# A change to a kernel

A Trainium2 kernel in raw Bass. Each change is traced through the code before it is run; then its result is given, and at the end why.

## The inputs

From the reference program:

~~~python
D_MODEL = 2048
BATCH = 1
SEQ = 256
DEPTH = 2
DEC_BATCH = 8
DEC_SEQ = 1
PAST_LEN = 2048
PAGE_SIZE = 128
RW_HD = 64
RW_W = D_MODEL // 4
RW_HEADS = RW_W // RW_HD
RW_LORA_W = 64
RW_LORA_A = 64
RW_LORA_V = 32
RW_LORA_G = 128
RW_P = 3 * RW_W + RW_LORA_W + RW_LORA_A + RW_LORA_G
RW_GN_EPS = 64e-5
RET_V = 128
RET_QK = 64
RET_W = 3 * D_MODEL // 8
RET_HEADS = RET_W // RET_V
RET_P = 2 * RET_HEADS * RET_QK + 2 * RET_W
ML_V = 128
ML_QK = 64
ML_W = D_MODEL - RW_W - RET_W
ML_HEADS = ML_W // ML_V
ML_P = 2 * ML_HEADS * ML_QK + 2 * ML_W + 2 * ML_HEADS
ML_GATE_CAP = 15.0
MIX_W = RW_W + RET_W + ML_W
P_TOTAL = RW_P + RET_P + ML_P
D_FF = ((8 * D_MODEL + 3 * 256 - 1) // (3 * 256)) * 256
CHUNK = 128
ROPE_BASE = 10000.0
LN_EPS = 1e-5
NORM_EPS = 1e-6
ALPHA = (2 * DEPTH) ** 0.25
BETA = (8 * DEPTH) ** -0.25
kernel_name = 'hymba_rwkv7_retnet_mlstm_step'
~~~

The reference program's inputs, by name, type and shape:

~~~text
x_prompt: float32 [1, 256, 2048]
x_sample: float32 [8, 1, 2048]
state_rw_shift: float32 [2, 8, 2048]
state_rw_wkv: float32 [2, 8, 8, 64, 64]
state_ret: float32 [2, 8, 6, 64, 128]
state_ml_c: float32 [2, 8, 6, 64, 128]
state_ml_n: float32 [2, 8, 6, 64]
state_ml_m: float32 [2, 8, 6]
ln0_g: float32 [2048]
ln0_b: float32 [2048]
w_in: float32 [2, 2048, 6412]
rw_mu: float32 [2, 1792]
rw_w0: float32 [2, 512]
rw_w2: float32 [2, 64, 512]
rw_a0: float32 [2, 512]
rw_a2: float32 [2, 64, 512]
rw_g2: float32 [2, 128, 512]
rw_kk: float32 [2, 512]
rw_ka: float32 [2, 512]
rw_rk: float32 [2, 512]
rw_lnx_g: float32 [2, 512]
rw_lnx_b: float32 [2, 512]
rw_v0: float32 [1, 512]
rw_v1: float32 [1, 2048, 32]
rw_vmu: float32 [1, 32]
rw_v2: float32 [1, 32, 512]
ml_ib: float32 [2, 6]
ml_fb: float32 [2, 6]
ml_norm: float32 [2, 768]
w_out: float32 [2, 2048, 2048]
ln1_g: float32 [2, 2048]
ln1_b: float32 [2, 2048]
w_gate: float32 [2, 2048, 5632]
w_up: float32 [2, 2048, 5632]
w_down: float32 [2, 5632, 2048]
ln2_g: float32 [2, 2048]
ln2_b: float32 [2, 2048]
~~~

## The kernel

This version passes the check below. Parts that the changes do not touch are left out, as marked.

~~~python
import numpy as np
import concourse.bass as bass
from concourse import mybir
F32 = mybir.dt.float32
F32R = mybir.dt.float32r
ALU = mybir.AluOpType
ACT = mybir.ActivationFunctionType
AX = mybir.AxisListType
D = 2048
SEQ, NS = 256, 8
T = SEQ + NS
TW = T + NS
DEPTH = 2
KB = D // 128
CH = 128
NCH = SEQ // CH
RW_W, RW_HEADS, RW_HD = 512, 8, 64
RW_BLK = RW_W // 128
RW_P = 3 * RW_W + 64 + 64 + 128
RW_PB = RW_P // 128
AH, AP_, AV = 6, 3, 128
P_TOTAL = 6412
PAST = 2048
# ... lines 24 to 29 left out
GC = 512
RING = 4
# ... lines 32 to 38 left out
GROUP_SLABS = KB // 2
TAIL = 12
IN_ORDER = (3, 4, 5, 6, 7, 0, 1, 2, TAIL, 8, 9, 10, 11)
IN_GROUPS = len(IN_ORDER)
OPEN, RET_FILL = 2, 5
RW_FILL = IN_GROUPS - OPEN - RET_FILL
# ... lines 45 to 49 left out
def constants():
# ... lines 51 to 53 left out
    half = (p // 64 == q // 64)
    swap = (q == (p ^ 32))
# ... lines 56 to 59 left out
    first = ((p // 2 == q // 2) & (p < q))
    levels = [((p // (2 * n) == q // (2 * n)) & (p % (2 * n) >= n) & (q % (2 * n) < n)) for n in (1, 2, 4, 8, 16, 32, 64)]
    masks = np.concatenate([strict, incl, first, incl, neg] + levels, 1).astype(f)
    inv = (f(10000.0) ** (-np.arange(32, dtype=f) / f(32))).astype(f)
    pos = np.concatenate([np.arange(SEQ), np.full(NS, PAST)]).astype(f)
# ... lines 65 to 92 left out
def build(nc, a, o):
    mm, tr = nc.tensor.matmul, nc.tensor.transpose
# ... lines 95 to 101 left out
    xh = put("x_hi", [128, KB, TW], F32R)
    xl = put("x_lo", [128, KB, TW], F32R)
    raw = put("w_raw", [128, RING, 2, GC])
    wh = put("w_hi", [128, RING, 2, GC], F32R)
    wl = put("w_lo", [128, RING, 2, GC], F32R)
    vfirst = put("v_first", [128, RW_BLK, T])
# ... lines 108 to 120 left out
    ident, halves, swap, ones = (base[:, i, :] for i in range(4))
# ... lines 122 to 125 left out
    BLK, BLW = T * 4, TW * 4
    O_H, O_L = 0, KB * BLK
    P_RET = 2 * KB * BLK
    P_RW = P_RET + 18 * BLW
    Z = P_RW + 14 * BLW
    P_X = Z + 8192 + 6144 + 1024
    P_T = P_X + 8 * BLK
    P_I = P_T + 8 * BLK
    P_END = P_I + 16 * BLK + 1600
    oh = at("o_hi", O_H, [128, KB, T], F32R)
    ol = at("o_lo", O_L, [128, KB, T], F32R)
    pret = at("p_ret", P_RET, [128, 18, T])
    px = at("p_rw", P_RW, [128, RW_PB, TW])
    mx = at("rw_kk_a", P_X, [128, 8, T])
    gate = at("rw_gate", P_T, [128, 4, T])
    bonus = at("rw_bonus", P_T + 4 * BLK, [128, 4, T])
# ... lines 142 to 179 left out
    tok = at("rw_tok", Z + 8192, [128, 3, RW_W])
# ... lines 181 to 219 left out
    rows = at("m_rows", B0 + 27840, [AH, 6, T])
# ... lines 221 to 230 left out
    ps = nc.alloc_psum_tensor("psum", [128, 8, 512], F32)
# ... lines 232 to 237 left out
    S = Names()
    raw_loaded = [nc.alloc_semaphore(f"raw_loaded{i}") for i in range(RING)]
    tail_loaded = [nc.alloc_semaphore(f"tail_loaded{i}") for i in range(RING)]
    class Own:
        def __init__(self, eng, sem):
            self.eng, self.sem, self.n = eng, sem, 0
# ... lines 244 to 267 left out
    def pairs(ap):
# ... lines 269 to 273 left out
    def slab0(l, part):
        n = l * LAYER_SLABS
        for name, slabs in (('in', IN_GROUPS * 8), ('out', 32), ('up', 16 * FF_GROUPS),
                            ('down', 4 * DOWN_SLABS)):
            if name == part:
                return n
            n += slabs
    def group0(l, part):
        n = 1 + l * LAYER_GROUPS
        for name, groups in (('in', OPEN), ('out', 4), ('up', 2 * FF_GROUPS), ('down', 4)):
            if name == part:
                return n
            n += groups
    def width(pos):
        return 3 if pos < IN_GROUPS and IN_ORDER[pos] == TAIL else 4
    def freed(l, pos):
        return l * sum(width(p) for p in range(OPEN, IN_GROUPS + 4)) + sum(width(p) for p in range(OPEN, pos + 1))
# ... lines 291 to 332 stand in the diff
            if self.i < self.goal:
                self.one(self.i)
                self.i += 1
        def to(self, name):
            self.goal = self.goals[name]
            while self.i < self.goal:
                self.step()
            following = self.names.index(name) + 1
            if following < len(self.names):
                self.goal = self.goals[self.names[following]]
    block = nc.Block()
    with block:
        @block.sync
        def _(sp):
# ... lines 347 to 350 left out
            def load(s, j, src, k0, c0):
                free(s)
                sp.dma_start(raw[:, j % RING, :, :], src[:, k0:k0 + 2, ds(c0, GC)]).then_inc(raw_loaded[j % RING], 16)
            sp.wait_ge(S.start_loaded, 48)
            for l in range(DEPTH):
                win = a['w_in'][l].rearrange("(k p) n -> p k n", p=128)
                v1 = a['rw_v1'][l - 1].rearrange("(k p) n -> p k n", p=128) if l else None
# ... lines 358 to 362 left out
                for i in range(8 * IN_GROUPS):
                    s, group, k = slab0(l, 'in') + i, IN_ORDER[i // 8], 2 * (i % 8)
                    if group == TAIL:
# ... lines 366 to 369 left out
                        if l:
                            sp.dma_start(rj[:, :, 320:352], v1[:, k:k + 2, :]).then_inc(tail_loaded[s % RING], 16)
# ... lines 372 to 397 left out
                        sp.dma_start(o['p_ret'][l, 0].rearrange("(p e) k v -> (e k) p v", e=2), st[:, 1, :, :]).then_inc(S.ret_stored, 16)
                    if i == 53:
# ... lines 400 to 406 stand in the diff
                        sp.dma_start(srw[:, i - first, :, :], rwi[i - first]).then_inc(S.rw_sample_loaded, 16)
                    if i == 103:
# ... lines 409 to 411 left out
                s = slab0(l, 'out')
                for part in ((2, 3, 4, 0, 1), (5, 6, 7)):
                    for g in range(4):
                        for j in part:
# ... lines 416 to 425 left out
                            if i == 28:
                                sp.wait_ge(S.a_done, 2 * l + 2)
# ... lines 428 to 462 left out
            sp.wait_ge(S.shift_stored, 32 * DEPTH)
            sp.wait_ge(S.rw_stored, 16 * 5 * DEPTH)
            sp.wait_ge(S.ret_stored, 16 * 4 * DEPTH)
            sp.wait_ge(S.ml_stored, 16 * 10 * DEPTH)
        @block.tensor
        def _(pe):
            def product(s, j, g, k0, last_k, bh, bl, nt, blocks=4, ready=None, setat=None):
                pe.wait_ge(S.lo_ready, s + 1)
                if k0 == 0 and g is not None:
                    pe.wait_ge(S.evacuated, g - 1)
                if setat is None:
                    setat = 4 * ((j // ((last_k + 1) // 2)) % 2)
                if ready is not None:
                    pe.wait_ge(S.x_ready, ready + (k0 // 4 + 2 if k0 else 1))
                for k in (k0, k0 + 1):
                    for n in range(blocks):
                        w0 = wh[:, j % RING, k - k0, 128 * n:128 * n + 128]
                        w1 = wl[:, j % RING, k - k0, 128 * n:128 * n + 128]
# ... lines 481 to 484 left out
                last.then_inc(S.slab_used, 1)
            def groups(s0, g0, bodies, kblocks, bh, bl, nt, ready=None, hidden=None):
                slabs = kblocks // 2
# ... lines 488 to 493 left out
            def kblock(s, half, k, bank0, bh, bl, first, last_k, blocks=4, nt=T):
                if not half:
                    pe.wait_ge(S.lo_ready, s + 1)
                for n in range(blocks):
                    w0 = wh[:, s % RING, half, 128 * n:128 * n + 128]
                    w1 = wl[:, s % RING, half, 128 * n:128 * n + 128]
                    out = ps[:, bank0 + n, 0:nt]
                    mm(out, w1, bh[:, k, 0:nt], start=(k == first), stop=False)
                    mm(out, w0, bl[:, k, 0:nt], start=False, stop=False)
# ... lines 503 to 556 stand in the diff
                last.then_inc(sem, 1)
            def turn_layer(l, bank, c0):
                pe.wait_ge(S.prm_loaded, 16 * (13 * (l + 1) + l))
# ... lines 560 to 562 left out
                for b in range(KB):
# ... lines 564 to 593 left out
            def attention(l, ml, n, bg):
                src = pml if ml else pret
# ... lines 596 to 598 left out
                for c in range(NCH):
                    bg.to(f'turn{c}')
                    if c:
# ... lines 602 to 607 stand in the diff
                        last = tr(ps[:, 5 + h // 4, 128 * (h % 4):128 * (h % 4) + 128],
                                  vT(h)[:, CH * c:CH * c + CH], ident)
                    last.then_inc(S.a_turned, 1)
                bg.to('score')
# ... lines 612 to 651 left out
                for p in range(AP_):
# ... lines 653 to 655 left out
                    elif ml or p > 1:
                        pe.wait_ge(S.a_pair_done, n * AP_ + (p if ml else 1))
# ... lines 658 to 685 left out
                bg.to('spread1')
# ... lines 687 to 690 left out
                bg.to('end')
            for l in range(DEPTH):
                pe.wait_ge(S.layer_taken, l + 1)
# ... lines 694 to 700 stand in the diff
                to_rows(lambda b: rows9[:, b, :], KB, 1 + NS, 4, S.shift_turned)
                bg.to('swap')
                pe.wait_ge(S.shift_rows, l + 1)
                pe.wait_ge(S.ret_in, l + 1)
                for b in range(4):
                    last = mm(ps[:, 4 + b, 0:T], swap, pret[:, b, 0:T], start=True, stop=True)
                last.then_inc(S.ret_swapped, 1)
                bg.to('swap1')
                pe.wait_ge(S.ret_swap_taken, l + 1)
                for b in range(4, 6):
# ... lines 711 to 717 stand in the diff
                pe.wait_ge(S.lora_loaded, 48 + 80 * l)
                def four(lhs, rhs):
# ... lines 720 to 722 left out
                four(lambda c: lora[0:64, 0, c], px[0:64, 12, 0:T]).then_inc(S.rw_wa, 1)
                bg.to('a')
                pe.wait_ge(S.rw_wa_taken, 2 * l + 1)
                four(lambda c: lora[64:128, 0, c], px[64:128, 12, 0:T]).then_inc(S.rw_wa, 1)
                bg.to('g')
                pe.wait_ge(S.rw_wa_taken, 2 * l + 2)
                four(lambda c: lora[:, 1, c], px[:, 13, 0:T]).then_inc(S.rw_g, 1)
# ... lines 730 to 750 left out
                last.then_inc(S.rw_bonus_sum, 1)
                for c in range(NCH):
# ... lines 753 to 762 left out
                    for q in range(2):
# ... lines 764 to 766 left out
                        for what, lhs0 in ((0, 18), (1, 4)):
                            if q:
                                pe.wait_ge(S.rw_pairs_taken, 4 * n + 1 + what)
                            for e in range(4):
# ... lines 771 to 773 left out
                                at_ = 256 * (e // 2)
# ... lines 775 to 865 left out
                bg.to('gnss')
# ... lines 867 to 870 left out
                bg.to('gnsp')
                pe.wait_ge(S.rw_gn_inv, l + 1)
                for b in range(4):
# ... lines 874 to 880 stand in the diff
                    tr(ps[:, 7, 8 * c:8 * c + AH], rows[:, 0, CH * c:CH * c + CH], ident[0:AH, 0:AH])
                bg.to('spread_m')
                pe.wait_ge(S.m_rows_m, l + 1)
                for h in range(AH):
                    last = mm(ps[:, 4 + h // 2, SEQ * (h % 2):SEQ * (h % 2) + SEQ], sel[0:AH, h, :], rows[:, 3, 0:SEQ],
                              start=True, stop=True)
                last.then_inc(S.m_spread, 1)
                bg.to('spread_e')
# ... lines 889 to 897 left out
                pe.wait_ge(S.a_done, 2 * l + 2)
                for g in range(4):
                    s = slab0(l, 'out') + OUT_A + 3 * g
                    if g == 1:
                        pe.wait_ge(S.bank_free, freed(l, IN_GROUPS + 3))
                    if g > 1:
                        pe.wait_ge(S.evacuated, group0(l, 'out') + g - 1)
# ... lines 905 to 909 left out
                for j in range(16):
                    product(s + j, j, g + j // 8, 2 * (j % 8), KB - 1, xh, xl, T)
                    if l + 1 < DEPTH and j == 11:
                        pe.wait_ge(S.evacuated, g + 1)
# ... lines 914 to 917 left out
            pe.wait_ge(S.x_ready, 10 * DEPTH + 5)
# ... lines 919 to 923 left out
        def _(act):
            own = Own(act, S.act_steps)
            A = nc.scalar.activation
            def hi4(s0):
                for j in range(RING):
                    act.wait_ge(raw_loaded[j], s0 * 4 + 16)
                    if not (isinstance(s0, int) and s0 < RING):
                        act.wait_ge(S.slab_used, s0 + (j - RING + 1))
                    A(wh[:, j, :, :], raw[:, j, :, :], ACT.Copy).then_inc(S.hi_ready, 1)
# ... lines 933 to 935 left out
            def hi1(s, turn=None):
                if turn is not None:
                    act.wait_ge(tail_loaded[s % RING], turn)
                act.wait_ge(raw_loaded[s % RING], 16 * (s // RING + 1))
                act.wait_ge(S.slab_used, s - RING + 1)
                A(wh[:, s % RING, :, :], raw[:, s % RING, :, :], ACT.Copy).then_inc(S.hi_ready, 1)
# ... lines 942 to 946 left out
            def behind(l, pos, plan_):
                def one(i):
                    at_, group = pos + i // 8, IN_ORDER[pos + i // 8]
                    for n in range(width(at_) if i % 8 == 7 else 0):
                        if n < width(at_) - 1:
                            act.wait_ge(S.bank_done, finished(l, at_, n))
                        else:
                            act.wait_ge(S.slab_used, slab0(l, 'in') + 8 * pos + i + 1)
                        if group < 3:
                            A(px[:, 4 * group + n, :], ps[:, n, 0:TW], ACT.Copy).then_inc(S.bank_free, 1)
                        elif group < 8:
                            A(pret[:, 4 * group - 14 + n, :], ps[:, n, 0:T], ACT.Copy).then_inc(S.bank_free, 1)
                        elif group == TAIL:
                            A(ptail[:, n, :], ps[:, n, 0:TW], ACT.Copy).then_inc(S.bank_free, 1)
                        else:
                            if group == 8 and n == 0:
# ... lines 963 to 969 stand in the diff
            act.dma_start(x_tok[0:NS, 2, :], a['x_sample'][:, 0, :]).then_inc(S.x_loaded, 16)
            act.dma_start(x_tok[:, 0:2, D // 2:D], xp[:, :, D // 2:D]).then_inc(S.start_loaded, 16)
# ... lines 972 to 978 left out
            def norm_parts(n, gam_, bet_, last=False, ahead=None):
# ... lines 980 to 985 left out
                for i, (b0, b1) in enumerate(PIECES):
# ... lines 987 to 992 left out
                    else:
                        own(ins)
                        A(xh[:, b0:b1, 0:T], Rp, ACT.Copy).then_inc(S.x_hi_ready, 1)
# ... lines 996 to 998 left out
            def attention(l, ml, n, bg):
                for c in range(NCH):
# ... lines 1001 to 1004 left out
                    A(vtok[:, c, 512:768], ps[:, 6, 0:256], ACT.Copy).then_inc(S.a_tok, 1)
# ... lines 1006 to 1008 left out
                A(kst[:, :, :].rearrange("p a k -> p (a k)"), ps[0:AH * NS, 4, 0:128 * AP_], ACT.Copy).then_inc(S.a_kv_ready, 1)
# ... lines 1010 to 1012 left out
                if ml:
                    A(sq[:, :, :], ay[:, :, :], ACT.Square).then_inc(S.a_squares, 1)
                    own(A(mdn[:, :], ps[0:AH, 6, 0:T], ACT.Abs))
                    act.sem_inc(S.m_absden, 1)
# ... lines 1017 to 1021 left out
                    A(sq[:, :, :], ay[:, :, :], ACT.Square).then_inc(S.a_squares, 1)
                    act.wait_ge(S.a_sumsq, n + 1)
                    A(ln_s[0:AH, :], ps[0:AH, 7, 0:T], ACT.Sqrt, bias=eps[0:AH, 1:2], scale=1.0 / AV).then_inc(S.a_std, 1)
# ... lines 1025 to 1033 stand in the diff
                if not ml:
                    act.wait_ge(S.shift_stored, 32 * (l + 1))
                A(oh[:, a0:a0 + AH, :], ay[:, :, :], ACT.Copy).then_inc(S.a_out_hi, 1)
                bg.to('end')
# ... lines 1038 to 1041 left out
            for q in (1, 3):
                act.wait_ge(S.x_turned, q + 1)
                A(R[:, 4 * q:4 * q + 4, :], ps[:, 4:8, 0:T], ACT.Copy).then_inc(S.x_taken_odd, 1)
            hi4(0)
            norm_parts(0, lambda b: prm0[:, b:b + 1], lambda b: prm0[:, 16 + b:17 + b], ahead=0)
            for l in range(DEPTH):
                hi_in(l, RING + 2)
                hi_in(l, RING + 3)
                his(slab0(l, 'in') + 2 * RING, 8 * OPEN - RING)
# ... lines 1051 to 1064 stand in the diff
                for b in range(4):
                    last = A(lw[:, b, :], ps[:, 4 + b, 0:T], ACT.Sigmoid, bias=col(l, 'rw_w0', b))
# ... lines 1067 to 1074 left out
                A(gate[:, :, :], ps[:, 4:8, 0:T], ACT.Copy).then_inc(S.rw_g_taken, 1)
# ... lines 1076 to 1093 left out
                if l:
                    bg.to('v')
                    act.wait_ge(S.rw_v, l)
                    for b in range(4):
# ... lines 1098 to 1106 stand in the diff
                    act.wait_ge(S.rw_turned, n + 1)
# ... lines 1108 to 1113 stand in the diff
                        bg.to(f'x{c}.{lev}')
                        for q in range(2):
                            m = 12 * n + 2 * lev + q
                            hs = slice(4 * q, 4 * q + 4)
                            act.wait_ge(S.rw_x, m + 1)
                            last = A(xm[:, hs, :], ps[:, 4 + q, 0:2 * CH].rearrange("p (h i) -> p h i", i=CH // 2), ACT.Copy)
                            if lev:
                                last = A(tm[:, hs, :], ps[:, 6 + q, :].rearrange("p (h i) -> p h i", i=CH), ACT.Copy)
# ... lines 1122 to 1125 left out
                    A(pairs(wsb[:, :].rearrange("p (h v) -> p h v", v=64)), halves_of(6, 64, RW_HEADS), ACT.Copy).then_inc(S.rw_w_kept, 1)
                    bg.to(f'u{c}')
                    act.wait_ge(S.rw_u, n + 1)
                    A(usb[:, :], ps[:, 4, :], ACT.Copy, scale=-1.0).then_inc(S.rw_u_kept, 1)
# ... lines 1130 to 1136 left out
                  scale=1.0 / RW_HD).then_inc(S.rw_gn_std, 1)
                bg.to('gnsp')
# ... lines 1139 to 1151 stand in the diff
                A(rows[:, 1, :], rows[:, 1, :], ACT.Exp)
                A(rows[:, 4, :], rows[:, 4, :], ACT.Exp)
                A(men[:, :], rows[:, 2, :], ACT.Exp, scale=-1.0).then_inc(S.m_rows_e, 1)
# ... lines 1155 to 1163 left out
                with act.Fori(0, FF_GROUPS) as it:
# ... lines 1165 to 1167 left out
                    act.wait_ge(S.slab_used, s + 4)
# ... lines 1169 to 1177 left out
            for t in range(2):
                act.wait_ge(S.y_turned, t + 1)
                A(y_tok[:, t, :].rearrange("p (a b) -> p a b", a=4), ps[:, 4 * t:4 * t + 4, :], ACT.Copy).then_inc(S.y_rows, 1)
            act.wait_ge(S.y_turned, 3)
            A(y_tok[0:NS, 2, :].rearrange("p (a b) -> p a b", a=4), ps[0:NS, 0:4, :], ACT.Copy).then_inc(S.y_rows, 1)
        @block.vector
        def _(dve):
# ... lines 1185 to 1190 left out
            dve.sem_inc(S.evacuated, 1)
            dve.sem_inc(S.gated, 1)
            def lo4(s0, slots=range(RING)):
                for j in slots:
                    dve.wait_ge(S.hi_ready, s0 + (j + 1))
                    TT(wl[:, j, :, :], raw[:, j, :, :], wh[:, j, :, :].bitcast(F32), ALU.subtract).then_inc(S.lo_ready, 1)
            def lo1(s):
                dve.wait_ge(S.hi_ready, s + 1)
                TT(wl[:, s % RING, :, :], raw[:, s % RING, :, :], wh[:, s % RING, :, :].bitcast(F32),
                   ALU.subtract).then_inc(S.lo_ready, 1)
            def out_part(l, i):
                s0, g0 = slab0(l, 'out'), group0(l, 'out')
                if i < OUT_A and i % 5 == 4:
                    q = i // 5
                    qs_ = slice(4 * q, 4 * q + 4)
                    for n in range(4):
                        if n < 3:
                            dve.wait_ge(S.bank_done, finished(l, IN_GROUPS + q, n))
                        else:
                            dve.wait_ge(S.slab_used, s0 + i + 1)
                        STT(R1[q][:, n, :], xh[:, 4 * q + n, 0:T].bitcast(F32), ALPHA, ps[:, n, 0:T],
                            ALU.mult, ALU.add).then_inc(S.bank_free, 1)
                    dve.wait_ge(S.bank_free, freed(l, IN_GROUPS + q))
                    own(STT(R1[q][:, :, :], xl[:, qs_, 0:T].bitcast(F32), ALPHA, R1[q][:, :, :], ALU.mult, ALU.add))
                if i >= OUT_A and (i - OUT_A) % 3 == 2:
                    q = (i - OUT_A) // 3
                    dve.wait_ge(S.slab_used, s0 + i + 1)
                    b0 = 4 * ((q + 1) % 2)
                    TT(R1[q][:, :, :], R1[q][:, :, :], ps[:, b0:b0 + 4, 0:T], ALU.add).then_inc(S.evacuated, 1)
                    dve.wait_ge(S.evacuated, g0 + q + 1)
                    if q == 1:
                        own(TT(gu[:, :, :], R1[0][:, :, :], R1[1][:, :, :], ALU.add))
                    if q > 1:
                        own(TT(gu[:, :, :], gu[:, :, :], R1[q][:, :, :], ALU.add))
                lo1(s0 + RING + i)
            def mix(l, b0, n, i):
                p, d = px[:, b0:b0 + n, :], diff[:, 0:n, :]
                if i == 0:
                    own(TT(d[:, :, 1:SEQ], p[:, :, 0:SEQ - 1], p[:, :, 1:SEQ], ALU.subtract))
                if i == 1:
                    own(TS(d[:, :, 0:1], p[:, :, 0:1], -1.0, None, ALU.mult))
                if i == 2:
                    own(TT(d[:, :, SEQ:T], p[:, :, T:TW], p[:, :, SEQ:T], ALU.subtract))
                if i == 3:
                    own(TT(d, d, over(cols(l, 'rw_mu', RW_PB)[:, b0:b0 + n], T), ALU.mult))
                if i == 4:
                    own(TT(p[:, :, 0:T], p[:, :, 0:T], d, ALU.add))
            def behind_ret(l):
                r0 = 8 * IN_ORDER.index(0) - 8 * OPEN + 9
                def one(i):
                    if i == r0:
                        dve.wait_ge(S.bank_free, freed(l, IN_ORDER.index(0)))
# ... lines 1243 to 1249 stand in the diff
                own(STT(Rb, xl[:, blk:blk + 4, 0:T].bitcast(F32), ALPHA, Rb, ALU.mult, ALU.add))
            def residual_group(used, blk, set_, g):
                Rb = R[:, blk:blk + 4, :]
                dve.wait_ge(S.slab_used, used)
                TT(Rb, Rb, ps[:, set_:set_ + 4, 0:T], ALU.add).then_inc(S.evacuated, 1)
                dve.wait_ge(S.evacuated, g)
                own(TT(gu[:, :, :], gu[:, :, :], Rb, ALU.add))
            def take_layer(l, bank, c0):
# ... lines 1258 to 1262 left out
                TT(xl[:, :, T:TW], sh, xh[:, :, T:TW].bitcast(F32), ALU.subtract).then_inc(S.layer_taken, 1)
            def norm(n, last=False, first=None, ahead=None):
# ... lines 1265 to 1280 left out
                def low(i):
                    b0, b1 = PIECES[i]
                    dve.wait_ge(S.x_hi_ready, 5 * n + i + 1)
                    TT(xl[:, b0:b1, 0:T], piece(n, i), xh[:, b0:b1, 0:T].bitcast(F32), ALU.subtract).then_inc(S.x_ready, 1)
# ... lines 1285 to 1295 left out
                def then(ins):
                    own(ins)
                    bg.step()
# ... lines 1299 to 1397 left out
            for l in range(DEPTH):
                dve.wait_ge(S.x_ready, 10 * l + 5)
                TT(rows9[:, :, :], xh[:, :, SEQ - 1:T].bitcast(F32), xl[:, :, SEQ - 1:T].bitcast(F32), ALU.add).then_inc(S.shift_cols, 1)
                dve.wait_ge(S.layer_taken, l + 1)
                own(TS(ka1[:, :], cols(l, 'rw_ka', 4), -1.0, 1.0, ALU.mult, ALU.add))
                s0, g0 = slab0(l, 'in'), group0(l, 'in')
                for g in range(OPEN):
                    for i in range(8):
                        if i == 7:
                            dve.wait_ge(S.slab_used, s0 + 8 * g + 8)
                            if g == 0:
                                v.tensor_copy(px[:, 12:14, :], ps[:, 0:2, 0:TW])
                                v.tensor_copy(pret[:, 0:2, :], ps[:, 2:4, 0:T]).then_inc(S.evacuated, 1)
                            else:
                                v.tensor_copy(pret[:, 2:6, :], ps[:, 4:8, 0:T]).then_inc(S.evacuated, 1)
                            dve.wait_ge(S.evacuated, g0 + g + 1)
# ... lines 1414 to 1417 left out
                        if g and i == 5:
                            dve.sem_inc(S.rw_mix, 1)
# ... lines 1420 to 1434 left out
                for dst, b0, t0 in ((qs, 0, AH), (kw, AP_, AH + AP_)):
                    for c in range(NCH):
                        cs = slice(CH * c, CH * c + CH)
# ... lines 1438 to 1444 stand in the diff
                    mix(l, 4, 4, i)
                for name in ('in', 'a', 'g'):
                    bg.to(name)
                dve.wait_ge(S.rw_wa_taken, 2 * l + 2)
                TT(mx[:, 0:4, :], px[:, 4:8, 0:T], over(cols(l, 'rw_kk', 4), T), ALU.mult).then_inc(S.rw_kk_raw, 1)
# ... lines 1450 to 1463 left out
                bg.to('kks')
                dve.wait_ge(S.rw_kk_spread, l + 1)
                then(TT(mx[:, 0:4, :], mx[:, 0:4, :], ps[:, 4:8, 0:T], ALU.mult))
                dve.wait_ge(S.rw_ka_done, l + 1)
                then(TT(px[:, 4:8, 0:T], px[:, 4:8, 0:T], tmp[:, :, :], ALU.mult))
# ... lines 1469 to 1478 stand in the diff
                    dve.wait_ge(S.bank_free, freed(l, IN_ORDER.index(TAIL)))
                    own(TT(diff[r, 0, 1:SEQ], ptail[r, 2, 0:SEQ - 1], ptail[r, 2, 1:SEQ], ALU.subtract))
                    own(TS(diff[r, 0, 0:1], ptail[r, 2, 0:1], -1.0, None, ALU.mult))
                    own(TT(diff[r, 0, SEQ:T], ptail[r, 2, T:TW], ptail[r, 2, SEQ:T], ALU.subtract))
                    STT(ptail[r, 2, 0:T], diff[r, 0, :], vmu[r, :], ptail[r, 2, 0:T], ALU.mult, ALU.add).then_inc(S.rw_v_in, 1)
                    dve.wait_ge(S.rw_v_first, 1)
                    dve.wait_ge(S.rw_v_in, l)
                    own(TT(diff[:, :, :], vfirst[:, :, :], px[:, 8:12, 0:T], ALU.subtract))
# ... lines 1487 to 1498 stand in the diff
                then(TT(px[:, 0:4, 0:SEQ], px[:, 0:4, 0:SEQ], ep[:, :, 0:SEQ], ALU.mult))
                kkv = mx[:, 0:4, 0:SEQ].rearrange("p b (c i) -> p b c i", i=CH)
# ... lines 1501 to 1506 stand in the diff
                    n = NCH * l + c
                    bg.to(f'tok{c}')
                    for q in range(2):
                        bg.to(f'more{c}' if q else f'pairs{c}')
# ... lines 1511 to 1514 left out
                        TT(pairs(qb[:, hs, :]), pv_[:, :, :, CH:2 * CH], each2(masks[:, 3, :], 2), ALU.mult).then_inc(S.rw_pairs_taken, 1)
# ... lines 1516 to 1526 left out
                    for lev in range(6):
                        bg.to(f'x{c}.{lev}')
                        for q in range(2 if lev < 5 else 0):
                            hs = slice(4 * q, 4 * q + 4)
                            dve.wait_ge(S.rw_x, 12 * n + 2 * lev + q + 1)
                            TT(lmk[:, hs, :], lm[:, hs, :], each(masks[:, 7 + lev, :], 4), ALU.mult)
                        bg.to(f'y{c}.{lev}')
                        for q in range(2):
# ... lines 1535 to 1539 left out
                            TT(y, y, yx, ALU.subtract).then_inc(S.rw_masked if lev < 5 else S.rw_inverted, 1)
# ... lines 1541 to 1563 left out
                spread = ps[:, 4:8, :].rearrange("p a (b v) -> p a b v", v=64)
                TT(s1t[:, :, :, :], spread, sam(18), ALU.mult).then_inc(S.rw_sample_taken, 1)
# ... lines 1566 to 1590 left out
                for b in range(4):
                    last = STT(yt[:, b, :], yt[:, b, :], col(l, 'rw_lnx_g', b), bonus[:, b, :], ALU.mult, ALU.add)
                own(last)
                TT(yt[:, :, :], yt[:, :, :], gate[:, :, :], ALU.mult).then_inc(S.rw_out, 1)
                dve.wait_ge(S.rw_out_hi, l + 1)
                TT(ol[:, 0:4, :], yt[:, :, :], oh[:, 0:4, :].bitcast(F32), ALU.subtract).then_inc(S.rw_done, 1)
# ... lines 1597 to 1603 stand in the diff
                own(v.tensor_copy(rows[:, 0, :], ptail[0:AH, 2, 0:T]))
                v.tensor_copy(rows[:, 1, :], ptail[32:32 + AH, 2, 0:T]).then_inc(S.m_gates_in, 1)
                own(TS(pml[:, AP_:2 * AP_, 0:T], pml[:, AP_:2 * AP_, 0:T], 0.125, None, ALU.mult))
                dve.wait_ge(S.m_logf, l + 1)
                for c in range(NCH):
                    cs = slice(CH * c, CH * c + CH)
                    own(v.tensor_tensor_scan(rows[:, 2, cs], ones[0:AH, :], rows[:, 1, cs], 0.0, ALU.mult, ALU.add))
                own(v.tensor_copy(rows[:, 2, SEQ:T], rows[:, 1, SEQ:T]))
                STT(rows[:, 0, :], rows[:, 0, :], CAP, rows[:, 2, :], ALU.mult, ALU.subtract).then_inc(S.m_rows_c, 1)
# ... lines 1613 to 1623 left out
                TT(rows[:, 3, SEQ:T], rows[:, 0, SEQ:T], rows[:, 4, SEQ:T], ALU.max).then_inc(S.m_rows_m, 1)
# ... lines 1625 to 1632 left out
                TT(rows[:, 4, :], rows[:, 4, :], rows[:, 3, :], ALU.subtract).then_inc(S.m_rows_x, 1)
# ... lines 1634 to 1724 left out
~~~

## The check

Each version is built for the chip and then run in the instruction-level simulator with its race detector on. The run must end, and the outputs must be finite and agree with the reference within bounds. A version can fail by a data race, a semaphore race, a deadlock, NaN or inf, wrong values, a read of memory that it has not written, or a refusal by the build. The simulator fills memory that was never written with NaN and refuses most reads of bytes that still belong to an earlier tile.

## Change 1, to the kernel above

~~~diff
--- before.py
+++ after.py
@@ -291,42 +291,47 @@
     def finished(l, pos, n):
         before = l * sum(width(p) - 1 for p in range(OPEN, IN_GROUPS + 4)) + sum(width(p) - 1 for p in range(OPEN, pos))
         return before + n + 1
-    def plan(steps, blocks):
+    def plan(steps, tiles):
         at_, out = 0, {}
         for name, n in steps:
-            at_ = min(at_ + n, blocks)
+            at_ = min(at_ + n, tiles)
             out[name] = at_
-        out['end'] = blocks
+        out['end'] = tiles
         return out
-    ret_steps = [('shift', 1), ('swap', 6), ('swap1', 6), ('turn0', 20), ('turn1', 2), ('score', 2), ('num0', 2), ('num1', 5),
-                 ('vt', 4), ('v0', 4), ('v1', 3), ('v2', 2), ('sy', 3), ('sumsq', 3), ('spread', 6), ('spread1', 4)]
-    def chunk_steps(c, before, x, y, after):
-        levels = [(f'{what}{c}.{lev}', n[lev]) for lev in range(6) for what, n in (('x', x), ('y', y))]
-        return [(f'{name}{c}', n) for name, n in zip(('tok', 'pairs', 'more', 'l'), before)] + levels + \
-               [(f'{name}{c}', n) for name, n in zip(('w', 'u', 'out'), after)]
+    def slab_of(pos, slabs, tile):
+        slab = 0
+        while tile >= 2 * slabs * width(pos):
+            tile, slab, pos = tile - 2 * slabs * width(pos), slab + slabs, pos + 1
+        return slab + tile // (2 * width(pos))
+    def chunk_steps(c, tok):
+        levels = [(f'{what}{c}.{lev}', n if lev else 6) for lev in range(6) for what, n in (('x', 2), ('y', 3))]
+        return [(f'tok{c}', tok), (f'pairs{c}', 5), (f'more{c}', 6), (f'l{c}', 4)] + levels + \
+               [(f'w{c}', 3), (f'u{c}', 3), (f'out{c}', 3)]
+    ret_steps = [('shift', 5), ('swap', 6), ('swap1', 5), ('turn0', 116), ('turn1', 5), ('score', 5), ('num0', 4), ('num1', 5),
+                 ('vt', 14), ('v0', 8), ('v1', 4), ('v2', 4), ('sy', 4), ('sumsq', 6), ('spread', 9), ('spread1', 5)]
+    rw_last = [('sa', 25), ('sv', 7), ('sy', 16), ('gn', 4), ('gnss', 7), ('gnsp', 8)]
     rw_steps = [
-        [('in', 3), ('a', 2), ('g', 2), ('kk', 5), ('kks', 2), ('bonus', 4)] +
-        chunk_steps(0, (4, 1, 1, 1), (1,) * 6, (1,) * 6, (2, 2, 2)) +
-        chunk_steps(1, (3, 1, 1, 1), (1,) * 6, (1,) * 6, (2, 2, 2)) +
-        [('sa', 4), ('sv', 4), ('sy', 4), ('gn', 3), ('gnss', 4), ('gnsp', 4)],
-        [('in', 3), ('a', 2), ('g', 2), ('kk', 5), ('kks', 2), ('v', 19), ('bonus', 2)] +
-        chunk_steps(0, (3, 1, 1, 1), (1,) * 6, (0, 1, 0, 1, 0, 0), (1, 1, 2)) +
-        chunk_steps(1, (2, 1, 1, 1), (1,) * 6, (0, 1, 0, 1, 0, 0), (1, 1, 2)) +
-        [('sa', 3), ('sv', 3), ('sy', 4), ('gn', 3), ('gnss', 4), ('gnsp', 3)]]
-    ml_steps = [('rows', 9), ('spread_m', 4), ('spread_e', 2), ('turn0', 2), ('turn1', 1), ('score', 1), ('num0', 2),
-                ('num1', 2), ('vt', 1), ('v0', 2), ('v1', 1), ('v2', 1), ('sy', 1), ('sumsq', 1), ('spread', 2),
-                ('spread1', 1)]
+        [('in', 0), ('a', 7), ('g', 7), ('kk', 11), ('kks', 9), ('bonus', 15)] +
+        chunk_steps(0, 34) + chunk_steps(1, 10) + rw_last,
+        [('in', 0), ('a', 7), ('g', 7), ('kk', 11), ('kks', 9), ('v', 80), ('bonus', 6)] +
+        chunk_steps(0, 24) + chunk_steps(1, 10) + rw_last]
+    ml_steps = [('rows', 70), ('spread_m', 12), ('spread_e', 4), ('turn0', 8), ('turn1', 4), ('score', 4), ('num0', 3),
+                ('num1', 4), ('vt', 9), ('v0', 9), ('v1', 3), ('v2', 3), ('sy', 3), ('sumsq', 5), ('spread', 8), ('spread1', 4)]
     OUT_A = 20
-    ml_plan = plan(ml_steps, 2 * OUT_A)
-    ret_plan = plan(ret_steps, 16 * RET_FILL)
-    rw_plan = [plan(rw_steps[l], 16 * RW_FILL) for l in range(DEPTH)]
+    RET_POS, RW_POS, OUT_POS = OPEN, OPEN + RET_FILL, IN_GROUPS
+    def tiles(pos, groups, slabs):
+        return sum(2 * slabs * width(p) for p in range(pos, pos + groups))
+    ret_plan = plan(ret_steps, tiles(RET_POS, RET_FILL, GROUP_SLABS))
+    rw_plan = [plan(rw_steps[l], tiles(RW_POS, RW_FILL, GROUP_SLABS)) for l in range(DEPTH)]
+    ml_plan = plan(ml_steps, tiles(OUT_POS, 4, OUT_A // 4))
     class Parts:
-        def __init__(self, plan_, one, slabs=GROUP_SLABS):
+        def __init__(self, plan_, one, pos, slabs=GROUP_SLABS):
             self.i, self.one, self.goals, before = 0, one, {}, 0
+            at_ = lambda tile: slab_of(pos, slabs, tile)
             for name, n in plan_.items():
-                self.goals[name] = max(before // 2, n // 2 - 2, (n - 1) // (2 * slabs) * slabs)
+                self.goals[name] = max(at_(before), at_(n) - 2, at_(max(n - 1, 0)) // slabs * slabs)
                 before = n
-            self.goals['end'] = plan_['end'] // 2
+            self.goals['end'] = at_(plan_['end'])
             self.names = list(self.goals)
             self.goal = self.goals[self.names[0]]
         def step(self):
@@ -400,7 +405,7 @@
                         sp.wait_ge(S.a_pair_done, 2 * AP_ * l + AP_)
                     if 53 <= i < 53 + AP_:
                         sp.dma_start(reo[i - 53], rsam[:, i - 53, :, :]).then_inc(S.ret_stored, 16)
-                    first = 95 if l else 92
+                    first = 96 if l else 88
                     if i == first:
                         sp.wait_ge(S.rw_inverted, 2 * NCH * (l + 1))
                     if first <= i < first + 4:
@@ -503,54 +508,47 @@
                     last = mm(out, w0, bh[:, k, 0:nt], start=False, stop=(k == last_k))
                 if half:
                     last.then_inc(S.slab_used, 1)
-            def by_bank(l, pos, s, k0, k1, bh, bl, nt, opens):
+            def tile(s, half, n, out, bh, bl, k, first, last_, nt):
+                w0 = wh[:, s % RING, half, 128 * n:128 * n + 128]
+                w1 = wl[:, s % RING, half, 128 * n:128 * n + 128]
+                mm(out, w1, bh[:, k, 0:nt], start=first, stop=False)
+                mm(out, w0, bl[:, k, 0:nt], start=False, stop=False)
+                return mm(out, w0, bh[:, k, 0:nt], start=False, stop=last_)
+            def slab_tiles(l, pos, s, k, bh, bl, nt, opens, closes):
                 pe.wait_ge(S.lo_ready, s + 1)
                 for n in range(width(pos)):
-                    if opens and pos > OPEN:
+                    if opens and pos > RET_POS:
                         pe.wait_ge(S.bank_free, freed(l, pos - 2) + min(n + 1, width(pos - 1)))
                     out = ps[:, n, 0:nt]
-                    for half, k in enumerate((k0, k1)):
-                        w0 = wh[:, s % RING, half, 128 * n:128 * n + 128]
-                        w1 = wl[:, s % RING, half, 128 * n:128 * n + 128]
-                        mm(out, w1, bh[:, k, 0:nt], start=(opens and not half), stop=False)
-                        mm(out, w0, bl[:, k, 0:nt], start=False, stop=False)
-                        last = mm(out, w0, bh[:, k, 0:nt], start=False, stop=(not opens and half == 1))
-                    if not opens and n < width(pos) - 1:
+                    tile(s, 0, n, out, bh, bl, k, opens, False, nt)
+                    yield
+                    last = tile(s, 1, n, out, bh, bl, k + 1, False, closes, nt)
+                    if n == width(pos) - 1:
+                        last.then_inc(S.slab_used, 1)
+                    elif closes:
                         last.then_inc(S.bank_done, 1)
-                last.then_inc(S.slab_used, 1)
-            class BehindIn:
-                def __init__(self, l, pos, plan_):
-                    self.l, self.pos, self.plan, self.i = l, pos, plan_, 0
+                    yield
+            def in_tiles(l, pos0, groups):
+                for pos in range(pos0, pos0 + groups):
+                    if pos == RET_POS:
+                        pe.wait_ge(S.evacuated, group0(l, 'in') + 1)
+                    nt = TW if IN_ORDER[pos] in (0, 1, 2, 3, TAIL) else T
+                    for j in range(GROUP_SLABS):
+                        yield from slab_tiles(l, pos, slab0(l, 'in') + 8 * pos + j, 2 * j, xh, xl, nt, j == 0, j == 7)
+            def out_tiles(l):
+                pe.wait_ge(S.a_done, 2 * l + 1)
+                for g in range(4):
+                    for j, k in enumerate((4, 6, 8, 0, 2)):
+                        if not g and k == 0:
+                            pe.wait_ge(S.rw_done, l + 1)
+                        yield from slab_tiles(l, OUT_POS + g, slab0(l, 'out') + 5 * g + j, k, oh, ol, T, j == 0, j == 4)
+            class Behind:
+                def __init__(self, stream, plan_):
+                    self.stream, self.plan, self.i = stream, plan_, 0
                 def to(self, name):
                     while self.i < self.plan[name]:
-                        pos, k = self.pos + self.i // KB, self.i % KB
-                        s = slab0(self.l, 'in') + 8 * pos + k // 2
-                        nt = TW if IN_ORDER[pos] in (0, 1, 2, 3, TAIL) else T
-                        if self.i == 0 and pos == OPEN:
-                            pe.wait_ge(S.evacuated, group0(self.l, 'in') + 1)
-                        if k in (0, KB - 2):
-                            by_bank(self.l, pos, s, k, k + 1, xh, xl, nt, k == 0)
-                            self.i += 2
-                        else:
-                            kblock(s, k % 2, k, 0, xh, xl, 0, KB - 1, width(pos), nt)
-                            self.i += 1
-            class BehindOut:
-                def __init__(self, l):
-                    self.l, self.i = l, 0
-                def to(self, name):
-                    while self.i < ml_plan[name]:
-                        pos, at_ = IN_GROUPS + self.i // 10, self.i % 10
-                        s, k = slab0(self.l, 'out') + self.i // 2, (4 + at_) % 10
-                        if self.i == 0:
-                            pe.wait_ge(S.a_done, 2 * self.l + 1)
-                        if self.i == 6:
-                            pe.wait_ge(S.rw_done, self.l + 1)
-                        if at_ in (0, 8):
-                            by_bank(self.l, pos, s, k, k + 1, oh, ol, T, at_ == 0)
-                            self.i += 2
-                        else:
-                            kblock(s, at_ % 2, k, 0, oh, ol, 4, 3)
-                            self.i += 1
+                        next(self.stream)
+                        self.i += 1
             def to_rows(src, n, w, bank0, sem):
                 for b in range(n):
                     last = tr(ps[0:w, bank0 + b // 4, 128 * (b % 4):128 * (b % 4) + 128], src(b), ident)
@@ -602,6 +600,7 @@
                         pe.wait_ge(S.a_tok, 2 * n + 1)
                     else:
                         pe.wait_ge(S.a_prepared, n + 1)
+                        pe.wait_ge(S.bank_free, freed(l, IN_GROUPS - 1 if ml else IN_ORDER.index(6)))
                     for p in range(AP_):
                         tr(ps[:, 4, 128 * p:128 * p + 128], kw[:, p, CH * c:CH * c + CH], ident)
                     for h in range(AH):
@@ -694,7 +693,7 @@
                 s, g = slab0(l, 'in'), group0(l, 'in')
                 for j in range(8 * OPEN):
                     product(s + j, j, g + j // 8, 2 * (j % 8), KB - 1, xh, xl, T if j // 8 else TW, ready=None if j // 8 else 10 * l)
-                bg = BehindIn(l, OPEN, ret_plan)
+                bg = Behind(in_tiles(l, RET_POS, RET_FILL), ret_plan)
                 bg.to('shift')
                 pe.wait_ge(S.evacuated, g + OPEN)
                 pe.wait_ge(S.shift_cols, l + 1)
@@ -711,7 +710,7 @@
                     last = mm(ps[:, b, 0:T], swap, pret[:, b, 0:T], start=True, stop=True)
                 last.then_inc(S.ret_swapped, 1)
                 attention(l, False, 2 * l, bg)
-                bg = BehindIn(l, OPEN + RET_FILL, rw_plan[l])
+                bg = Behind(in_tiles(l, RW_POS, RW_FILL), rw_plan[l])
                 bg.to('in')
                 pe.wait_ge(S.a_done, 2 * l + 1)
                 pe.wait_ge(S.rw_in, l + 1)
@@ -874,7 +873,7 @@
                     last = mm(ps[:, 4 + b, 0:T], sel[:, AH + b, :], ln_s[0:RW_HEADS, :], start=True, stop=True)
                 last.then_inc(S.rw_gn_spread, 1)
                 bg.to('end')
-                bg = BehindOut(l)
+                bg = Behind(out_tiles(l), ml_plan)
                 bg.to('rows')
                 pe.wait_ge(S.m_rows_c, l + 1)
                 for c in range(NCH):
@@ -963,7 +962,7 @@
                                 act.wait_ge(S.a_done, 2 * l + 1)
                             A(pml[:, 4 * (group - 8) + n, :], ps[:, n, 0:T], ACT.Copy).then_inc(S.bank_free, 1)
                     hi_in(l, 8 * pos + RING + i)
-                return Parts(plan_, one)
+                return Parts(plan_, one, pos)
             act.dma_start(base[:, :, :].rearrange("p a b -> p (a b)"), a['c_base']).then_inc(S.x_loaded, 16)
             xp = a['x_prompt'][0].rearrange("(t p) d -> p t d", p=128)
             act.dma_start(x_tok[:, 0:2, 0:D // 2], xp[:, :, 0:D // 2]).then_inc(S.x_loaded, 16)
@@ -1025,9 +1024,10 @@
                 if ml:
                     A(mgate[:, 0:4, :], pml[:, 12:16, 0:T], ACT.Sigmoid)
                     A(mgate[:, 4:6, :], ptail[:, 0:2, 0:T], ACT.Sigmoid).then_inc(S.a_gate, 1)
-                else:
+                bg.to('spread')
+                if not ml:
+                    act.wait_ge(S.bank_free, freed(l, IN_ORDER.index(7)))
                     A(rtmp[:, :, :], pret[:, 12:18, 0:T], ACT.Sigmoid).then_inc(S.a_gate, 1)
-                bg.to('spread')
                 bg.to('spread1')
                 a0 = 10 if ml else 4
                 act.wait_ge(S.a_out, n + 1)
@@ -1051,14 +1051,14 @@
                 act.wait_ge(S.rw_mix, l + 1)
                 A(px[0:64, 12, 0:T], px[0:64, 12, 0:T], ACT.Tanh)
                 A(px[:, 13, 0:T], px[:, 13, 0:T], ACT.Sigmoid).then_inc(S.rw_in, 1)
-                bg = behind(l, OPEN, ret_plan)
+                bg = behind(l, RET_POS, ret_plan)
                 bg.to('shift')
                 act.wait_ge(S.shift_turned, l + 1)
                 A(shift_out[:, :].rearrange("p (a b) -> p a b", a=4), ps[0:1 + NS, 4:8, :], ACT.Copy).then_inc(S.shift_rows, 1)
                 for name in ('swap', 'swap1'):
                     bg.to(name)
                 attention(l, False, 2 * l, bg)
-                bg = behind(l, OPEN + RET_FILL, rw_plan[l])
+                bg = behind(l, RW_POS, rw_plan[l])
                 bg.to('in')
                 act.wait_ge(S.ret_stored, 64 * (l + 1))
                 act.wait_ge(S.rw_wa, 2 * l + 1)
@@ -1098,9 +1098,6 @@
                         last = A(vsg[:, b, :], ps[:, 4 + b, 0:T], ACT.Sigmoid, bias=col(l, 'rw_v0', b))
                     last.then_inc(S.rw_v_taken, 1)
                 bg.to('bonus')
-                if l == 0:
-                    act.wait_ge(S.rw_v_mixed, 1)
-                    A(vfirst[:, :, :], px[:, 8:12, 0:T], ACT.Copy).then_inc(S.rw_v_first, 1)
                 for c in range(NCH):
                     n = NCH * l + c
                     bg.to(f'tok{c}')
@@ -1108,6 +1105,9 @@
                     A(tok[:, :, :], ps[:, 4:7, :], ACT.Copy).then_inc(S.rw_tok, 1)
                     for name in ('pairs', 'more', 'l'):
                         bg.to(f'{name}{c}')
+                    if n == 0:
+                        act.wait_ge(S.rw_v_mixed, 1)
+                        A(vfirst[:, :, :], px[:, 8:12, 0:T], ACT.Copy).then_inc(S.rw_v_first, 1)
                     act.wait_ge(S.rw_l, n + 1)
                     A(pairs(lm[:, :, :]), halves_of(4, CH, RW_HEADS), ACT.Copy).then_inc(S.rw_l_kept, 1)
                     for lev in range(6):
@@ -1139,13 +1139,13 @@
                 act.wait_ge(S.rw_out, l + 1)
                 A(oh[:, 0:4, :], yt[:, :, :], ACT.Copy).then_inc(S.rw_out_hi, 1)
                 bg.to('end')
-                bg = Parts(ml_plan, lambda i: hi1(slab0(l, 'out') + RING + i), OUT_A // 4)
-                bg.to('rows')
+                bg = Parts(ml_plan, lambda i: hi1(slab0(l, 'out') + RING + i), OUT_POS, OUT_A // 4)
                 act.wait_ge(S.m_gates_in, l + 1)
                 own(A(rows[:, 0, :], rows[:, 0, :], ACT.Tanh, bias=mlb2[:, 0:1], scale=1.0 / CAP))
                 own(A(rows[:, 1, :], rows[:, 1, :], ACT.Tanh, bias=mlb2[:, 1:2], scale=1.0 / CAP))
                 own(A(rows[:, 1, :], rows[:, 1, :], ACT.Sigmoid, scale=CAP))
                 A(rows[:, 1, :], rows[:, 1, :], ACT.Ln).then_inc(S.m_logf, 1)
+                bg.to('rows')
                 bg.to('spread_m')
                 bg.to('spread_e')
                 act.wait_ge(S.m_rows_x, l + 1)
@@ -1243,7 +1243,7 @@
                     if r0 <= i < r0 + 5:
                         mix(l, 0, 4, i - r0)
                     lo1(slab0(l, 'in') + 8 * OPEN + RING + i)
-                return Parts(ret_plan, one)
+                return Parts(ret_plan, one, RET_POS)
             def residual_x(blk):
                 Rb = R[:, blk:blk + 4, :]
                 own(TS(Rb, xh[:, blk:blk + 4, 0:T].bitcast(F32), ALPHA, None, ALU.mult))
@@ -1438,7 +1438,7 @@
                         last = TT(dst[:, :, cs], pret[:, b0:b0 + AP_, cs], rdec[:, t0:t0 + AP_, :], ALU.mult)
                 last.then_inc(S.a_prepared, 1)
                 attention(l, False, 2 * l, bg)
-                bg = Parts(rw_plan[l], lambda i: lo1(s0 + 8 * (OPEN + RET_FILL) + RING + i))
+                bg = Parts(rw_plan[l], lambda i: lo1(s0 + 8 * RW_POS + RING + i), RW_POS)
                 then = (lambda ins: (own(ins), bg.step()))
                 dve.wait_ge(S.bank_free, freed(l, IN_ORDER.index(1)))
                 for i in range(5):
@@ -1469,10 +1469,10 @@
                 then(TT(tmp[:, :, :], px[:, 0:4, 0:T], px[:, 4:8, 0:T], ALU.mult))
                 TT(tmp[:, :, :], tmp[:, :, :], over(cols(l, 'rw_rk', 4), T), ALU.mult).then_inc(S.rw_bonus_in, 1)
                 then(TT(mx[:, 4:8, :], mx[:, 4:8, :], mx[:, 0:4, :], ALU.mult))
-                dve.wait_ge(S.bank_free, freed(l, IN_ORDER.index(2)))
-                for i in range(5):
-                    mix(l, 8, 4, i)
                 if l:
+                    dve.wait_ge(S.bank_free, freed(l, IN_ORDER.index(2)))
+                    for i in range(5):
+                        mix(l, 8, 4, i)
                     bg.to('v')
                     r = slice(64, 96)
                     dve.wait_ge(S.lora_loaded, 48 + 80 * l)
@@ -1487,12 +1487,7 @@
                     dve.wait_ge(S.rw_v_taken, l)
                     own(TT(diff[:, :, :], diff[:, :, :], vsg[:, :, :], ALU.mult))
                     then(TT(px[:, 8:12, 0:T], px[:, 8:12, 0:T], diff[:, :, :], ALU.add))
-                    bg.to('bonus')
-                else:
-                    dve.sem_inc(S.rw_v_mixed, 1)
-                    bg.to('bonus')
-                dve.wait_ge(S.rw_bonus_sum, l + 1)
-                then(TT(bonus[:, :, :], ps[:, 4:8, 0:T], px[:, 8:12, 0:T], ALU.mult))
+                bg.to('bonus')
                 dve.wait_ge(S.rw_exps, l + 1)
                 then(TT(px[:, 4:8, 0:SEQ], px[:, 4:8, 0:SEQ], em[:, :, 0:SEQ], ALU.mult))
                 then(TT(mx[:, 4:8, 0:SEQ], mx[:, 4:8, 0:SEQ], em[:, :, 0:SEQ], ALU.mult))
@@ -1501,6 +1496,13 @@
                 epv = ep[:, :, 0:SEQ].rearrange("p b (c i) -> p b c i", i=CH)
                 then(TT(kkv[:, :, :, 1:CH], kkv[:, :, :, 1:CH], epv[:, :, :, 0:CH - 1], ALU.mult))
                 then(TT(kkv[:, :, :, 0], kkv[:, :, :, 0], enam[:, :, :], ALU.mult))
+                if l == 0:
+                    dve.wait_ge(S.bank_free, freed(l, IN_ORDER.index(2)))
+                    for i in range(5):
+                        mix(l, 8, 4, i)
+                    dve.sem_inc(S.rw_v_mixed, 1)
+                dve.wait_ge(S.rw_bonus_sum, l + 1)
+                then(TT(bonus[:, :, :], ps[:, 4:8, 0:T], px[:, 8:12, 0:T], ALU.mult))
                 v.tensor_copy(eend[:, :, :], epv[:, :, :, CH - 1]).then_inc(S.rw_scaled, 1)
                 dve.wait_ge(S.rw_scaled, l + 1)
                 for c in range(NCH):
@@ -1597,7 +1599,7 @@
                 bg.to('end')
                 dve.wait_ge(S.rw_stored, 80 * (l + 1))
                 dve.wait_ge(S.bank_free, freed(l, IN_GROUPS - 1))
-                bg = Parts(ml_plan, lambda i: out_part(l, i), OUT_A // 4)
+                bg = Parts(ml_plan, lambda i: out_part(l, i), OUT_POS, OUT_A // 4)
                 then = (lambda ins: (own(ins), bg.step()))
                 dve.wait_ge(S.mlb_loaded, 32 * (l + 1))
                 own(TS(mlb2[:, :], mlb[:, :], 1.0 / CAP, None, ALU.mult))
~~~

### Trace

1. The hunks in order:
- `plan`, `slab_of`, `chunk_steps`, step tables: background work is counted in tiles (half a slab × one bank), and `Parts` goals use the new unit.
- SP: `first` goes from 95/92 to 96/88.
- PE: `by_bank`, `BehindIn`, `BehindOut` become generators over banks 0 to 3, with `bank_done`, `slab_used`, `bank_free`.
- PE attention: a new `bank_free` wait before the chunk-0 transposes.
- PE: the users of `Behind`.
- ACT: `Parts(plan_, one, pos)`; the `rtmp` sigmoid moves behind `bg.to('spread')` with a wait; the `vfirst` copy moves into chunk 0; the mLSTM gate chain moves ahead of `bg.to('rows')`.
- DVE: `Parts` arguments; for l = 0 the `px[8:12]` mix moves later, and the bonus product moves for both layers.

2. Tile totals. Retention covers positions 2 to 6, groups 5, 6, 7, 0, 1: 5 × 64 = 320. RWKV covers positions 7 to 12, with TAIL at position 8 of width 3: 64 + 48 + 4 × 64 = 368. Output: 4 × 40 = 160. `slab_tiles` yields twice per bank, so a generator yields exactly those counts and `next` never meets its end. `slab_of` gives 40, 48 and 20 for the ends; `width(17)` is 4 because its first test is false.

3. Does the accumulation stay whole? The first tile of bank n in slab 0 has `start=opens`, the second has start False, and the last slab's half 1 has `stop=closes`. By the Trainium skill's PSUM page, start clears the whole 2 KiB bank over the written quadrants; one bank holds one group and the visible foreground uses banks 4 to 7. No second group is cleared.

4. Do the counts match? A closing slab gives `bank_done` for n < width-1 and `slab_used` on the last bank, as `finished` and the ACT waits expect. `slab_used` comes once per slab. Opening position 9, bank 3, waits for `freed(l,7)+min(4,3)`, all three TAIL banks; bank 3 was freed for position 7 already. `out_tiles` walks k 4,6,8,0,2 with `rw_done` before k = 0 of the first group, and `a_done` first. These close.

5. Can a helper goal overtake PE or starve it? A goal is at most `at_(n)`, so each step needs only slabs PE has finished by tile n. It is at least `at_(n)-2`, while PE needs step slab-4; and the multiple of `slabs` frees the preceding group before an opening tile.
- First trips: shift n=5, goal 0, PE in slab 0.
- Middle: turn0 n=132, `at_`=16, goal max(2,14,16)=16. Step 15 frees position 3, and tiles 128 to 131 open banks 0 and 1 of position 4.
- Last: end is 320, goal 40.

6. The new PE wait: `freed(0, IN_ORDER.index(6))` = `freed(0,3)` = 8. ACT's steps up to the turn0 goal of 16 produce exactly those 8. Group 5 fills `pret[6:10]` and group 6 `pret[10:14]`, which covers a six-block V from 6. For the mLSTM call `freed(l,12)` is already reached before its DVE phase starts. No cycle arises from either.

7. Is `pret[12:18]` complete for `rtmp`? The wait is `freed(l,4)`, 12 for l = 0. At spread, n=200: goal max(at_(191)=23, 25-2, 24)=24, so step 23 has freed position 4. ACT therefore does not wait for its own later work. If DVE awaits `a_gate` before its spread goal, it has done 23 steps at sumsq, giving lo through slab 26, and PE needs only slab 24. The DVE wait itself is left out.

8. The l = 0 mix. DVE waits for `freed(0,7)`, ACT step 7. At bonus (49) both helpers have goal max(4,4,0)=4, so lo reaches relative slab 7, enough for PE to finish tile 63. ACT then goes to tok0 (83): goal max(6,9,8)=9, which includes step 7. PE's tok0 tiles precede its foreground wait if the omitted lines follow the visible pattern. No cycle is found.

9. Does the later mix damage `ep`/`em` through `diff`? In the earlier order the mix ran before DVE's `rw_exps` wait, possibly beside ACT's writing, so overlap of those buffers is not suggested. The addresses are left out. `rw_v_mixed` and the bonus product both precede `rw_scaled`; `own` completes the mix before the signal. `bonus` reads mixed `px[8:12]` and banks 4 to 7 after `rw_bonus_sum`.

10. `vfirst`: ACT waits `rw_v_mixed` after `l0`, and DVE produced it before `rw_scaled`, so it is available. Layer 1 waits `rw_v_first`. The next visible writers of `px[8:12]` are ACT itself in layer 1 and the later DVE mix behind `bank_free`. A DVE write inside the omitted chunk lines is not visible.

11. Layer 1, v: plan 114, `at_`=16, goal 16; TAIL is free at step 15. Before `bg.to('v')` DVE awaits position 7. kks goal is 3, but four `then` calls follow it, reaching lo slab 10; PE needs slab 7. PE can then open position 9 at tile 112.

12. SP. Layer 0: y1.5 ends at tile 206, goal 27, hi through relative slab 30; SP stops around relative slab 32 (88-56). Layer 1: y1.5 at 267, goal 35, hi through 38; stop at 40. Neither starves the inversion. The last sample load, relative 35 or 43, needs lo of 31 or 39: out1 goals are 28 and 36, steps 27 and 35. This fits exactly, if the omitted `free` waits for lo of the ring predecessor. At i = 53, retention needs at most hi relative 29, slab 45, so no block there.

13. mLSTM: DVE gives `m_gates_in`, ACT now gives `m_logf` without any PE step, and DVE gives `m_rows_c`. Rows n=70: `at_`=8, goal max(0,6,5)=6, lo through slab 9, PE needs 8; step 4 frees position 13 for tile 40. The chain closes.

14. No fault follows from the printed lines. The riskiest new access is the `rtmp` read of `pret[12:18]`, closed by `act.wait_ge(S.bank_free, freed(l, IN_ORDER.index(7)))`. The residual risk is a deadlock from omitted SP thresholds or from waits in omitted attention lines. The forecast is a pass.

Verdict before the run: it passes the check (chance of passing: 80 in 100).

### Result

The version passed the check. It also gave the right result on a Trainium2 chip.

## Why change 1 passed

A near version deadlocked:

~~~text
DeadlockException: Deadlock detected!
simulate(): machine quiescent with 52 timeline(s) still parked — deadlock:
  core 0 I-16261: parked on SemWait { wait: SyncWait { sync_type: semaphore, id: 100, ant_name: Some("raw_loaded0"), wait_mode: sem_ge_imm, wait_value: Some(464), wait_reg: None }, receive_overhead_ns: 4 }
  core 0 I-18203: parked on SemWait { wait: SyncWait { sync_type: semaphore, id: 245, ant_name: Some("m_logf"), wait_mode: sem_ge_imm, wait_value: Some(1), wait_reg: None }, receive_overhead_ns: 7 }
[cut]
~~~

From that version to this one:

~~~diff
--- before.py
+++ after.py
@@ -1141,5 +1141,4 @@
                 bg.to('end')
                 bg = Parts(ml_plan, lambda i: hi1(slab0(l, 'out') + RING + i), OUT_POS, OUT_A // 4)
-                bg.to('rows')
                 act.wait_ge(S.m_gates_in, l + 1)
                 own(A(rows[:, 0, :], rows[:, 0, :], ACT.Tanh, bias=mlb2[:, 0:1], scale=1.0 / CAP))
@@ -1147,4 +1146,5 @@
                 own(A(rows[:, 1, :], rows[:, 1, :], ACT.Sigmoid, scale=CAP))
                 A(rows[:, 1, :], rows[:, 1, :], ACT.Ln).then_inc(S.m_logf, 1)
+                bg.to('rows')
                 bg.to('spread_m')
                 bg.to('spread_e')
~~~

The place that could break most easily is the start of the mLSTM gates. The new `('rows', 70)` gives `at_(70)` = 8 and a goal of max(0, 6, 5) = 6. ACT's `rows` steps then run `hi1` on slabs 108 to 113. The old entry of 9 gave goal 2, slabs 108 and 109, so the old order `bg.to('rows')` before the gates was harmless there.

In the near version ACT takes those steps before producing `m_logf`. At i = 4, slab 104 + 4 + 4 = 112 needs `raw_loaded0` >= 16 × 29 = 464, which is exactly the printed wait. Slot 0 still holds raw slab 108. DVE's `lo1(108)` is its first output step, and DVE is likely the timeline parked on `m_logf` >= 1. SP is likely held in `free(s)`, whose body is left out. The cycle is ACT, SP, DVE, ACT.

This version runs the `ACT.Ln` with `.then_inc(S.m_logf, 1)` before `bg.to('rows')`. It needs only `m_gates_in`, so DVE goes on to its output steps and slot 0 is released.

The rule comes from the code and the message: a four-slot ring lets ACT run at most four raw slabs past DVE's last low part. DVE ended the previous phase at slab 107.

The trace in hindsight. The forecast was right, and step 13 decided it: `m_logf` "without any PE step". Its goal of 6 and the slabs recount correctly. Step 13 did not follow SP's reload of slot 0, so it did not show why the moved `bg.to('rows')` matters, and step 14 ranked the `rtmp` read as the riskiest place instead. Step 9 rested on left-out addresses, steps 7 and 8 partly on left-out waits, step 10 on left-out chunk lines, and step 12 on the unseen body of `free` and SP's thresholds. The pass settles these for the simulator: no deadlock from SP's 88 and 96, no harmful overlap through `diff`. The correct result on the chip is reported separately.

To carry over. When a change raises how many background ring steps one engine takes before producing a signal, count the slots: if a step needs a reload that waits for the engine parked on that signal, the signal must come first.
